# A change to a kernel

A Trainium2 kernel in Tile. Each change is traced through the code before it is run; then its result is given, and at the end why.

## The inputs

From the reference program:

~~~python
D_MODEL = 1024
BATCH = 1
SEQ = 512
DEPTH = 1
D_MIX = D_MODEL
DIFF_WIDTH = D_MIX // 2
DIFF_HEADS = 4
DIFF_QK_DIM = 64
DIFF_V_DIM = DIFF_WIDTH // DIFF_HEADS
NSA_WIDTH = D_MIX - DIFF_WIDTH
NSA_HEADS = 8
NSA_HEAD_DIM = NSA_WIDTH // NSA_HEADS
NSA_KV_HEADS = 2
NSA_GROUP = NSA_HEADS // NSA_KV_HEADS
CMP_BLOCK = 32
CMP_STRIDE = 16
CMP_HIDDEN = 256
SEL_BLOCK = 64
SEL_TOPK = 8
N_LOCAL_BLOCKS = 2
FORCE_BONUS = 1000.0
WINDOW = 512
Q_BLOCK = 128
SEL_Q_BLOCK = 32
RMS_EPS = 1e-6
NEG_BIG = -1e30
COL_DIFF_Q = DIFF_HEADS * 2 * DIFF_QK_DIM
COL_DIFF_K = DIFF_HEADS * 2 * DIFF_QK_DIM
COL_DIFF_V = DIFF_WIDTH
COL_DIFF_Z = DIFF_WIDTH
COL_NSA_Q = NSA_WIDTH
COL_NSA_KV = 6 * NSA_KV_HEADS * NSA_HEAD_DIM
COL_NSA_Z = NSA_WIDTH
COL_NSA_GATE = 3 * NSA_HEADS
IN_COLS = COL_DIFF_Q + COL_DIFF_K + COL_DIFF_V + COL_DIFF_Z + COL_NSA_Q + COL_NSA_KV + COL_NSA_Z + COL_NSA_GATE
D_CONV = 512
CONV_K = 3
N_HEADS = 8
HEAD_DIM = 64
D_ATTN = N_HEADS * HEAD_DIM
N_IDX_HEADS = 8
def setup_inputs(seed=0):
    out = dict(first_inputs(seed))
    for name, value in second_inputs(seed + 1).items():
        if name != "x":
            out[name + "_2"] = value
    return out
def setup_inputs(seed=0):
    import zlib
    import numpy as np
    out = dict(_drawn_inputs(seed))
    spreads = {}
    factors = {'norm_g': 2.673,
     'diff_q_norm_g': 4.71,
     'diff_k_norm_g': 5.756,
     'diff_lambda_q1': 34.09,
     'diff_lambda_k2': 3.112,
     'diff_subln_g': 4.824,
     'nsa_q_norm_g': 8.0,
     'nsa_k_norm_g': 8.0,
     'cmp_pos': 3.667,
     'cmp_b1': 8.0,
     'g_mix_2': 2.696,
     'b_gate_2': 8.0,
     'g_ffn_2': 11.792,
     'g_final_2': 7.745,
     'rel_bias_2': 3.434}
    for name, (base, spread) in spreads.items():
        noise = np.random.default_rng([zlib.crc32(name.encode()), seed]).standard_normal(out[name].shape)
        drawn = base * np.exp(spread * noise) if base else spread * noise
        out[name] = __import__('jax').numpy.asarray(drawn.astype(out[name].dtype))
    for name, factor in factors.items():
        out[name] = (out[name] * factor).astype(out[name].dtype)
    return out
~~~

## The kernel

This version passes the check below. Parts that the changes do not touch are left out, as marked.

~~~python
import contextlib
import heapq
import math
import concourse.bass as bass
import concourse.tile as tile
from concourse import mybir
from concourse.masks import make_identity
F32 = mybir.dt.float32
F32R = mybir.dt.float32r
AF = mybir.ActivationFunctionType
OP = mybir.AluOpType
AX = mybir.AxisListType.X
P = 128
T = 512
NT = 4
D = 1024
EPS = 1e-6
NEG = -1e30
TAKEN = -3e38
D_FF = 2816
LAG1, LAG2, DEPTH, AHEAD = 12000, 4000, 8, 2
LAG = {"hid": 6000, "qr": 7500, "kr": 4000, "q": 6000, "k": 11000, "nk": 9500, "i": 6500, "h": 8000, "pc": 7500, "od": 4000, "or": 3000}
FILL = {"b": 900, "c0": 1200, "c1": 2800, "d0": 2000, "d1": 2000, "d2": 500, "d3": 100, "i": 1100, "n0": 1000, "n1": 600, "n2": 1000, "n3": 5100, "t": 1900}
WAHEAD, LOADS, DNS = 3, 6, 4000.0
RAWS = 2
KF = ("11", "21")
SEQ = "d0 d1 n0 n1 n2 d2 d3 n3"
DRAIN = True
CMPAT = 1
ORDER = "dk0 dQ0 kvc dv0 nQ0:01 nkv0:01 dz nkv1 nz nQ1 dQ1 dk1 dv1"
POOL = {"s": 3, "d": 0, "n": 1, "i": 2, "t": 3, "b": 1, "f": 1}
WARM = 24
XP = 2
SPLITS = 3000
BOTH = 0
TAIL = {"d": 1, "n": 0, "b": 2, "c": 0}
BUFS = {"k8": 13, "k4": 13, "kf": 3, "k2": 19, "kh": 4, "sm": 28}
def span(i):
    return (i + 1) * P
class Kernel:
    def __init__(self, tc, pool, psum, dram, h):
        self.tc = tc
        self.nc = tc.nc
        self.pool = pool
        self.psum = psum
        self.dram = dram
        self.h = h
        self.clock = 0.0
        self.pending = []
        self.tails = []
        self.serial = 0
        self.queue = []
        self.after = None
        self.busy = False
        self.done = set()
        self.units = []
        self.raws = {}
        self.parts = {}
        self.loaded = 0
        self.split = 0
        self.taken = 0
        self.phase = "s"
        self.credit = 0.0
        self.filling = False
    def t(self, cls, shape, dt=F32, name="w"):
        return self.pool.tile(shape, dt, name=name, tag=cls, bufs=BUFS[cls])
    def const(self, shape, name, dt=F32):
        return self.pool.tile(shape, dt, name=name, tag="c_" + name, bufs=1)
    def ps(self, shape, dt=F32, name="ps"):
        return self.psum.tile(shape, dt, name=name, tag="ps", bufs=8)
    def spend(self, ns):
        self.clock += ns
        if self.busy:
            return
        self.busy = True
        while self.pending and self.pending[0][0] <= self.clock:
            fn = heapq.heappop(self.pending)[3]
            fn()
        self.busy = False
    def advance(self):
        self.spend(max(0.0, self.pending[0][0] - self.clock))
    def defer(self, ns, fn, tag=None):
        heapq.heappush(self.pending, (self.clock + ns, self.serial, tag, fn))
        self.serial += 1
    def flush(self, tag=None):
        was, self.busy = self.busy, True
        while True:
            due = [e for e in self.pending if tag is None or e[2] == tag]
            if not due:
                break
            e = min(due, key=lambda e: e[:2])
            self.pending.remove(e)
            heapq.heapify(self.pending)
            e[3]()
        self.busy = was
    def drain(self, tag=None):
        while any(tag is None or e[2] == tag for e in self.pending):
            if not self.step():
                self.advance()
    def dense(self, tag, gen):
        self.queue.append((tag, gen, self.after))
    def step(self):
        while self.queue:
            tag, gen, after = self.queue[0]
            if after is not None and after not in self.done:
                return False
            try:
                next(gen)
                return True
            except StopIteration:
                self.queue.pop(0)
                self.done.add(tag)
        return False
    def later(self, fn, keep):
        self.tails.append(fn)
        while len(self.tails) > keep:
            self.tails.pop(0)()
        return fn
    def settle(self, fn=None):
        while self.tails if fn is None else fn in self.tails:
            self.tails.pop(0)()
    def fill(self, ns):
        self.credit = min(self.credit + ns, ns + 1300)
        while self.credit > 0 and self.queue:
            self.filling = True
            went = self.step()
            self.filling = False
            if not went:
                break
    def ensure(self, *tags):
        for tag in tags:
            while tag not in self.done:
                assert self.step() or tag in self.done, tag
            self.drain(tag) if DRAIN else self.flush(tag)
    def mm(self, out, lhsT, rhs, start, stop):
        self.nc.tensor.matmul(out, lhsT, rhs, start=start, stop=stop, skip_group_check=True)
        n = 1
        for s in rhs.shape[1:]:
            n *= s
        four = rhs.dtype == F32
        self.cost = getattr(self, "cost", 0.0) + (max(n * 1.68, 214.0) if four else max(n, 256) * 0.42)
    def mm3(self, out, a, b, start, stop):
        (ah, al), (bh, bl) = a, b
        self.mm(out, ah, bh, start, False)
        self.mm(out, ah, bl, False, False)
        self.mm(out, al, bh, False, stop)
    def tr(self, out, in_, ident):
        self.nc.tensor.transpose(out, in_, ident)
        self.cost = getattr(self, "cost", 0.0) + (56.0 if in_.dtype == F32R else 109.0)
    def tick(self):
        c, self.cost = getattr(self, "cost", 0.0), 0.0
        if self.filling and not self.busy:
            self.credit -= c
        self.spend(c)
    def unit(self, srcs, nk, n, cls="k4", ns=5160.0):
        self.units.append((srcs, nk, n, cls, ns))
    def _load(self):
        srcs, nk, n, cls, _ = self.units[self.loaded]
        raw = self.t(cls, [P, nk, n], F32, "raw")
        for c0, ap in srcs:
            self.nc.sync.dma_start(raw[:, :, c0:c0 + ap.shape[-1]], ap)
        self.raws[self.loaded] = raw
        self.loaded += 1
    def _split(self):
        _, nk, n, cls, _ = self.units[self.split]
        raw = self.raws.pop(self.split)
        hi = self.t(cls, [P, nk, n], F32R, "whi")
        lo = self.t(cls, [P, nk, n], F32R, "wlo")
        self.nc.scalar.copy(hi, raw)
        every = POOL[self.phase]
        (self.nc.gpsimd if every and self.split and self.split % every == 0 else self.nc.vector).tensor_tensor(
            lo, raw, hi.bitcast(F32), op=OP.subtract)
        self.parts[self.split] = (hi, lo)
        self.split += 1
    def prefetch(self, ahead):
        while self.loaded < min(max(self.taken, self.split) + ahead, len(self.units)):
            self._load()
    def take(self):
        j = self.taken
        self.taken += 1
        self.prefetch(RAWS)
        while self.split < len(self.units) and (
                self.split <= j or sum(u[4] for u in self.units[j + 1:self.split]) < SPLITS):
            if self.split >= self.loaded:
# ... lines 185 to 190 left out
def krows(w, k0, nk, c0, n):
    return w[k0 * P:(k0 + nk) * P, c0:c0 + n].rearrange("(k p) n -> p k n", p=P)
def parts_of(total, step):
    out, k = [], 0
    while k < total:
        out.append((k, min(step, total - k)))
        k += step
    return out
def buckets():
    import numpy as np
    n = np.arange(512)
    large = 16 + (np.log(np.maximum(n, 1).astype(np.float32) / np.float32(16))
                  / np.float32(math.log(128 / 16)) * np.float32(16)).astype(np.int32)
    return np.where(n < 16, n, np.minimum(large, 31))
def build(tc, pool, psum, dram, h):
    nc = tc.nc
    K = Kernel(tc, pool, psum, dram, h)
    t, ps, defer, tick = K.t, K.ps, K.defer, K.tick
    V, A, G = nc.vector, nc.scalar, nc.gpsimd
# ... lines 210 to 217 left out
        def __missing__(self, name):
            self[name] = MAKE[name]()
            return self[name]
    S, MAKE = Lazy(), {}
    def copy(eng, o, i):
        if eng is A:
            A.copy(o, i)
        else:
            eng.tensor_copy(o, i)
    def sm(n=8, name="s"):
        return t("sm", [P, n], F32, name)
    def f32(ap):
        return ap.bitcast(F32)
    def bcast(ap, n):
        return bass.AP(tensor=ap.tensor, offset=ap.offset, ap=[[0, P]] + list(ap.ap))
    def gen_ii(tag, lhs, w, cols, n, parts, evac, packed=True, wr=None, beside=(), cls="k4", ns=5160.0):
        for k0, nk in parts:
            srcs, c = [], 0
# ... lines 236 to 239 left out
            for piece in beside:
                piece.load()
        per = 2 if packed else 1
        def gen():
            banks = None
            for pi, (k0, nk) in enumerate(parts):
# ... lines 246 to 249 left out
                for tt in range(NT):
                    a, bank = tt % per, banks[tt // per]
                    for k in range(nk):
                        K.mm3(bank[:, a, :], lhs(k0 + k, tt), (wh[:, k, :], wl[:, k, :]),
                              pi == 0 and k == 0 and a == 0, last and k == nk - 1)
                    if last and a == per - 1:
                        evac(tt - a, per, bank)
                    tick()
# ... lines 258 to 262 left out
    def gen_i(tag, rhs, w, tiles, evac, nk=8, base=0):
# ... lines 264 to 268 left out
        def gen():
            for grp in groups:
                wh, wl = K.take()
                for gi, m in enumerate(grp):
                    o = ps([P, T], name="acc")
                    for k in range(nk):
                        a = (wh[:, k, gi * P:(gi + 1) * P], wl[:, k, gi * P:(gi + 1) * P])
                        K.mm3(o, a, rhs(k), k == 0, k == nk - 1)
                        if k % 2 and k < nk - 1:
                            tick()
                            yield
# ... lines 280 to 282 left out
        K.dense(tag, gen())
    def gen_tt(tag, lhs, w, nk, evac, per=1, cls="k4"):
        blocks = parts_of(nk, per)
        for k0, n in blocks:
# ... lines 287 to 303 left out
    def rms_rows(halves, gB, both=False):
        ss, r = sm(2), sm(1)
        xn = [t("k2", [P, T], F32, "xn") for _ in range(2)]
        for c, a in enumerate(halves):
            junk = t("k2", [P, T], F32, "junk")
            A.activation(junk, a, AF.Square, scale=1.0 / 32.0, accum_out=ss[:, c:c + 1])
        if both:
            (G if both == 2 else V).tensor_tensor(xn[1], halves[1], gB[:, T:], op=OP.mult)
        G.tensor_scalar(r, ss[:, 0:1], ss[:, 1:2], EPS, op0=OP.add, op1=OP.add)
        G.tensor_tensor(r, r, mhalf, op=OP.pow)
        V.scalar_tensor_tensor(xn[0], halves[0], r, gB[:, :T], op0=OP.mult, op1=OP.mult)
        if both:
            A.activation(xn[1], xn[1], AF.Copy, scale=r)
        else:
            V.scalar_tensor_tensor(xn[1], halves[1], r, gB[:, T:], op0=OP.mult, op1=OP.mult)
        return xn
    def new_hT():
        return [[t("k8", [P, 4, T], F32R, "hT") for _ in range(2)] for _ in range(2)]
    def put_hT(xn, tt, hT):
        for b in range(2):
            pt = ps([P, 4, P], name="pt")
            for k in range(4):
                K.tr(pt[:, k, :], xn[b][:, k * P:(k + 1) * P], identF)
            s = slice(tt * P, (tt + 1) * P)
            A.copy(hT[0][b][:, :, s], pt)
            V.tensor_sub(hT[1][b][:, :, s], pt, f32(hT[0][b][:, :, s]))
        tick()
    def lhs_of(name):
        def f(k, tt):
            a = S[name]
            if K.pending:
                K.flush((name, tt))
            s = slice(tt * P, (tt + 1) * P)
            return a[0][k // 4][:, k % 4, s], a[1][k // 4][:, k % 4, s]
        return f
    def rhs_of(name):
        def f(k):
            a = S[name]
            for tt in range(NT if K.pending else 0):
                K.flush((name, tt))
            return a[0][k // 4][:, k % 4, :], a[1][k // 4][:, k % 4, :]
        return f
    xin = [t("kf" if tt < 3 else "k4", [P, D], F32, "xt") for tt in range(NT)]
    gB1 = t("k4", [P, D], F32, "gB")
    def x_load(tt):
        for c in range(XP):
            a = slice(c * D // XP, (c + 1) * D // XP)
            (nc.scalar if tt == 1 else nc.sync).dma_start(xin[tt][:, a], x[tt * P:(tt + 1) * P, a])
# ... lines 352 to 366 left out
    NV = 65
    maskc = K.const([P, T], "maskc")
    DM = K.const([P, T], "DM")
# ... lines 370 to 374 left out
    rel_rows = dram.tile([8, 640], F32, name="rel_rows")
    rel_all = dram.tile([8, P, 640], F32, name="rel_all")
    vec = K.const([P, NV], "vec")
    GD = K.const([P, 64], "GD")
    GN = K.const([P, 3, 64], "GN")
    c01 = K.const([P, 2], "c01")
    def constants():
# ... lines 382 to 394 left out
        for c, nm in enumerate(("q1", "k1", "q2", "k2")):
# ... lines 396 to 405 left out
        V.tensor_scalar(maskc, dist, 0.0, NEG, op0=OP.is_gt, op1=OP.mult)
# ... lines 407 to 409 left out
        V.tensor_scalar(cmask, cmask, 0.0, NEG, op0=OP.is_gt, op1=OP.mult)
        V.tensor_scalar(rowok, rowok, 31.0, None, op0=OP.is_ge)
# ... lines 412 to 414 left out
        lj = t("k2", [P, 2, 64], F32, "junk")
        ls = sm(2)
        for c in range(2):
            V.tensor_tensor_reduce(out=lj[:, c, :], in0=lmb[:, 2 * c, :], in1=lmb[:, 2 * c + 1, :], scale=1.0,
                                   scalar=0.0, op0=OP.mult, op1=OP.add, accum_out=ls[:, c:c + 1])
        le = sm(2)
        A.activation(le, ls, AF.Exp)
        V.memset(c01[:, 0:1], 1.0)
        V.scalar_tensor_tensor(c01[:, 1:2], le[:, 1:2], -(0.8 - 0.6), le[:, 0:1], op0=OP.add, op1=OP.subtract)
    def relative_rows():
        nc.sync.dma_start(rbT, h["rel_bias_2"].rearrange("b h -> h b"))
        rel = t("k4", [P, 640], F32, "rel")[0:8]
        G.memset(rel, 0.0)
        bk = buckets()
        a = 0
        while a < 512:
            b = a
            while b < 512 and bk[b] == bk[a]:
                b += 1
            G.tensor_copy(rel[:, 512 - b:512 - a], rbT[:, int(bk[a]):int(bk[a]) + 1].to_broadcast([8, b - a]))
# ... lines 435 to 438 left out
    def head_rms(view, n):
        sq = t("k2", [P, n, 64], F32, "sq")
        A.activation(sq, view, AF.Square, scale=0.125)
        ss = sm(8)
        V.tensor_reduce(ss[:, :n], sq, axis=AX, op=OP.add)
        V.tensor_scalar(ss[:, :n], ss[:, :n], EPS, None, op0=OP.add)
        r = sm(8)
        G.tensor_tensor(r[:, :n], ss[:, :n], mhalf.to_broadcast([P, n]), op=OP.pow)
        return r
    def cls(n):
        return "k4" if n > 4 else "k2"
    def pair_split(src, n):
        q = t(cls(n), [P, n, 2, 64], F32R, "qs")
        A.copy(q[:, :, 0, :], src)
        V.tensor_sub(q[:, :, 1, :], src, f32(q[:, :, 0, :]))
        return q
    def dup_split(kn, n):
        kh = t(cls(n), [P, n, 2, 64], F32R, "kh")
        kl = t(cls(n), [P, n, 2, 64], F32R, "kl")
        b = kn[:, :, None, :].to_broadcast([P, n, 2, 64])
        A.copy(kh, b)
        V.tensor_sub(kl, b, f32(kh))
        return kh, kl
    def heads_T(src, n, t0, put, wait, tag):
        def go():
            for a in range(n):
                for eng, dst, srcs in put(a):
                    pt = ps([P, len(srcs), P], F32R, name="pt")
                    for c, s in enumerate(srcs):
                        K.tr(pt[:, c, :], s.rearrange("p l d -> p (l d)"), identR)
                    copy(eng, dst[:, :, (t0 + a) * P:(t0 + a + 1) * P], f32(pt))
            tick()
        defer(wait, go, tag)
# ... lines 472 to 479 left out
            def go():
                V.tensor_mul(r[:, :m], r[:, :m], qsc[:, qrow, 0:n].rearrange("p a c -> p (a c)"))
                qn = t("k2", [P, m, 64], F32, "qn")
                V.tensor_tensor(qn, view, r[:, :m, None].to_broadcast([P, m, 64]), op=OP.mult)
                qs = pair_split(qn, m)
                heads_T(qs, n, t0, lambda a: [(A, S[dst], [qs[:, 4 * a + c] for c in range(4)])], LAG["q"], dst)
            defer(LAG["qr"], go, dst)
        return evac
    def dk_evac(u):
        def evac(t0, n, bank):
            view = bank.rearrange("p a (c d) -> p (a c) d", d=64)
            r = head_rms(view, 8)
            R = t("k2", [P, 8, 64], F32, "R")
            G.tensor_tensor(R, GD[:, None, :].to_broadcast([P, 8, 64]), r[:, :, None].to_broadcast([P, 8, 64]),
                            op=OP.mult)
            def go():
                kn = t("k2", [P, 8, 64], F32, "kn")
                V.tensor_tensor(kn, view, R, op=OP.mult)
                kh, kl = dup_split(kn, 8)
                heads_T(None, n, t0, lambda a: [(A, S["dKd%d" % u], [kh[:, 4 * a + c] for c in range(4)]),
                                                (V, S["dKl%d" % u], [kl[:, 4 * a + c] for c in range(4)])],
                        LAG["k"], "dk%d" % u)
            defer(LAG["kr"], go, "dk%d" % u)
        return evac
    def dv_evac(u):
        def evac(t0, n, bank):
            d = S["dV%d" % u]
            A.copy(d[:, 0, t0:t0 + 2, :], bank)
            V.tensor_sub(d[:, 1, t0:t0 + 2, :], bank, f32(d[:, 0, t0:t0 + 2, :]))
        return evac
    def ng_evac(tt, bank):
        ex = sm(24)
        A.activation(ex, bank[:, 0, 256:280], AF.Exp, scale=-1.0)
        V.tensor_scalar(ex, ex, 1.0, None, op0=OP.add)
        V.reciprocal(gates[:, tt, :], ex)
    def softmax_rows(sc, bias, scale, n, z):
        p = t("k2", [P, T], F32, "p")
        nm = sm(1)
        V.tensor_tensor_reduce(out=p[:, :n], in0=sc[:, :n], in1=bias, scale=-scale, scalar=3e38,
                               op0=OP.add, op1=OP.min, accum_out=nm)
        S["exp"] = A.activation(p[:, :n], p[:, :n], AF.Exp, scale=-1.0, bias=nm, accum_out=z).ins
        return p
    def new_PT():
        return ([t("k4", [P, 2, T], F32R, "PTa") for _ in range(2)],
                [t("k2", [P, 2, 256], F32R, "PTb") for _ in range(2)])
    def probs_T(p, i, PT):
        pt = ps([P, i + 1, P], name="pt")
        for kt in range(i + 1):
            K.tr(pt[:, kt, :], p[:, kt * P:(kt + 1) * P], identF)
        m = min(i + 1, 2)
        pieces = [(pt[:, 0:m], [a[:, 0:m, i * P:(i + 1) * P] for a in PT[0]])]
        if i >= 2:
            pieces.append((pt[:, 2:i + 1], [a[:, 0:i - 1, (i - 2) * P:(i - 1) * P] for a in PT[1]]))
        for src, (dh, dl) in pieces:
            A.copy(dh, src)
            V.tensor_sub(dl, src, f32(dh))
        tick()
    def pv(o, PT, vals, first, last):
        for kt in range(NT):
            b = [a[:, kt, kt * P:] for a in PT[0]] if kt < 2 else [a[:, kt - 2, (kt - 2) * P:] for a in PT[1]]
            K.mm3(o[:, kt * P:], vals(kt), b, first and kt == 0, last and kt == NT - 1)
        tick()
    def pv_pair(o, PT, vals, first, last):
        for kt in range(NT):
            v = vals(kt)
            for c in range(2):
                b = PT[0][c][:, kt, kt * P:] if kt < 2 else PT[1][c][:, kt - 2, (kt - 2) * P:]
                K.mm(o[:, kt * P:], v, b, first and kt == 0 and c == 0, last and kt == NT - 1 and c == 1)
        tick()
    def fold(dst, o):
        low = t("k2", [P, T], F32, "low")
        A.copy(low[0:64], o[64:P])
        V.tensor_tensor(dst, o[0:64], low[0:64], op=OP.add)
    def scores(q, kd, kl, n):
        sc = ps([P, n], name="sc")
        K.mm(sc, q, kd[:, :n], True, False)
        K.mm(sc, q, kl[:, :n], False, True)
        return sc
    flight = [0]
    def enter():
        while flight[0] >= DEPTH:
            K.advance()
        flight[0] += 1
    def silu(name):
        if name + "s" not in S:
            z = S[name + "s"] = S[name]
            A.activation(z, z, AF.Silu)
            if name == "dz":
                for hd in range(4):
                    G.tensor_scalar(z[:, hd, :], z[:, hd, :], vec[:, 28:29], 0.8, op0=OP.mult, op1=OP.mult)
        return S[name]
    held, spread_heads = [], [0]
# ... lines 572 to 619 left out
            def tail(z=z, pp=pp, n=n):
                rz = sm(2)
                V.reciprocal(rz, z)
                V.tensor_mul(rz, rz, c01)
                G.tensor_scalar(pp[1][:, :n], pp[1][:, :n], rz[:, 1:2], 1.0, op0=OP.mult, op1=OP.mult)
                V.scalar_tensor_tensor(pp[0][:, :n], pp[0][:, :n], rz[:, 0:1], pp[1][:, :n], op0=OP.mult, op1=OP.add)
            K.later(tail, TAIL["d"])
            def go(i=i, p=pp[0], tail=tail):
                K.settle(tail)
                flight[0] -= 1
                if i == 0:
                    st["PT"] = new_PT()
                probs_T(p, i, st["PT"])
                if i == NT - 1:
                    defer(LAG2, finish, "diff")
# ... lines 635 to 641 left out
        for nm in ("dQ%d", "dKd%d", "dKl%d", "nQ%d", "nK%d"):
            MAKE[nm % u] = lambda: t("k8", [P, 4, T], F32R, "qk")
        MAKE["dV%d" % u] = lambda: t("k8", [P, 2, 4, 256], F32R, "dV")
    for nm in ("dz", "nz"):
        MAKE[nm] = lambda: t("k8", [P, 4, T], F32, "z")
    def z_evac(name, m0):
        def evac(m, o):
            A.copy(S[name][:, m - m0, :], o)
        return evac
    def nv_make():
        return t("k4", [P, 2, 4, P], F32R, "nV")
    def nkv_evac(g):
        MAKE["nV%d" % g] = nv_make
        def evac(t0, n, bank):
            kv = bank.rearrange("p a (b v d) -> p (a b) v d", v=2, d=64)
            r = head_rms(kv[:, :, 0, :], 4)
            R = t("k2", [P, 2, 2, 64], F32, "R")
# ... lines 659 to 665 left out
            def go():
                kn = t("k2", [P, 4, 64], F32, "kn")
                V.tensor_tensor(kn, kv[:, :, 0, :], R.rearrange("p a b d -> p (a b) d"), op=OP.mult)
                kh, kl = dup_split(kn, 4)
                heads_T(None, n, t0, lambda a: [(A, S["nK%d" % g], [kh[:, 2 * a], kh[:, 2 * a + 1],
                                                                   kl[:, 2 * a], kl[:, 2 * a + 1]])],
                        LAG["nk"], "nkv%d" % g)
            defer(LAG["kr"], go, "nkv%d" % g)
        return evac
    KC = K.const([P, 64], "KC")
    def cmp_evac(m, o):
# ... lines 677 to 683 left out
        def go():
            Af = t("k4", [P, 16, 2, 32], F32, "Af")
            G.memset(Af[:, :, :, 31:32], 0.0)
            for c in range(2):
                ev = X2[c].rearrange("p (c b l) -> p l b c", b=8, l=2)[:, 0]
                for a in range(2):
                    pos = vec[:, 33 + 16 * v + 8 * a:33 + 16 * v + 8 * a + 8]
                    G.tensor_tensor(Af[:, 8 * a:8 * a + 8, c, 0:31], ev[:, :, a:a + 31],
                                    pos[:, :, None].to_broadcast([P, 8, 31]), op=OP.add)
            At = t("k8", [P, 16, 2, 64], F32R, "At")
            Am = Af.rearrange("p m h c -> p m (h c)")
            A.copy(At[:, :, 0, :], Am)
# ... lines 696 to 698 left out
    class Compress:
        def __init__(self, v):
            self.v, self.loaded, self.k0 = v, 0, 0
        def load(self):
            if self.loaded < 16:
                K.unit([(0, krows(cw1[self.v], self.loaded, 4, 0, 256))], 4, 256, ns=860.0)
                self.loaded += 4
        def step(self):
# ... lines 707 to 719 left out
            if self.k0 == 16:
                H = t("k2", [P, 256], F32, "H")
                A.copy(H, self.bank)
                def go():
                    pt = ps([P, 2, P], name="pt")
                    hid = t("kh", [P, 2, 64], F32, "hid")
                    tmp = t("kh", [P, 2, 64], F32, "tmp")
                    for k in range(2):
                        K.tr(pt[:, k, :], H[:, k * P:(k + 1) * P], identF)
# ... lines 729 to 738 left out
    def cmp_finish():
        for v in range(2):
# ... lines 741 to 745 left out
            if v == 0:
                junk = t("kh", [P, 64], F32, "junk")
                ss = sm(1)
                A.activation(junk[0:64], pr, AF.Square, scale=0.125, accum_out=ss[0:64])
                V.tensor_scalar(ss[0:64], ss[0:64], EPS, None, op0=OP.add)
                r = sm(1)
                G.tensor_tensor(r[0:64], ss[0:64], mhalf[0:64], op=OP.pow)
                kn = t("kh", [P, 64], F32, "kn")
                V.tensor_scalar(kn[0:64], pr, r[0:64], None, op0=OP.mult)
                kd = t("kh", [P, 2, 64], F32, "kd")
                V.tensor_tensor(kd[0:64], kn[0:64, None, :].to_broadcast([64, 2, 64]),
                                GN[0:64, 0:1, :].to_broadcast([64, 2, 64]), op=OP.mult)
                def go(kd=kd):
                    pk = ps([P, 64], name="pt")
                    K.tr(pk, kd[0:64].rearrange("p a d -> p (a d)"), identF[0:64, 0:64])
                    A.copy(KC, pk)
                    tick()
                defer(2500, go, "kc")
            else:
                VBf = t("k2", [P, 8, 64], F32, "VBf")
                G.memset(VBf, 0.0)
                vc = t("kh", [P, 64], F32, "vc")
                A.copy(vc[0:64], pr)
                for g in range(2):
                    for c in range(4):
                        nc.sync.dma_start(VBf[c * 32:(c + 1) * 32, 4 * g + c, :], vc[g * 32:(g + 1) * 32, :])
                def split():
                    VB = t("k4", [P, 8, P], F32R, "VB")
                    A.copy(VB[:, :, 0:64], VBf)
                    V.tensor_sub(VB[:, :, 64:P], VBf, f32(VB[:, :, 0:64]))
                    S["VB"] = VB
                defer(5000, split, "vb")
            tick()
    def cmp_attention(g):
        st = {}
        def rows(tt):
            sc = ps([P, 4, 32], name="sc")
            for c in range(4):
                K.mm(sc[:, c, :], f32(S["nQ%d" % g][:, c, tt * P:(tt + 1) * P]), KC[:, g * 32:(g + 1) * 32],
                     c == 0, c == 3)
            s = t("kh", [P, 4, 32], F32, "ps_c")
            nm, z = sm(4), sm(4)
            for c in range(4):
                V.tensor_tensor_reduce(out=s[:, c, :], in0=sc[:, c, :], in1=cmask[:, tt, :],
# ... lines 790 to 794 left out
            def tail():
                V.reciprocal(z, z)
                V.tensor_mul(z, z, gates[:, tt, 4 * g:4 * g + 4])
                if tt == 0:
                    V.tensor_scalar(z, z, rowok, None, op0=OP.mult)
                G.tensor_tensor(s, s, z[:, :, None].to_broadcast([P, 4, 32]), op=OP.mult)
            K.later(tail, TAIL["c"])
            def go():
                K.settle(tail)
                if tt == 0:
                    st["pc"] = ps([P, 4, P], name="pt")
                K.tr(st["pc"][:, tt, :], s.rearrange("p a c -> p (a c)"), identF)
                if tt == NT - 1:
                    PC = [t("k2", [P, T], F32R, "PC") for _ in range(2)]
                    pc = st["pc"].rearrange("p a b -> p (a b)")
                    A.copy(PC[0], pc)
                    V.tensor_sub(PC[1], pc, f32(PC[0]))
                    S["PC%d" % g] = PC
                tick()
# ... lines 814 to 816 left out
    def nsa_pair(j, fill, beside=None):
        g = j // 2
        st = {}
        def finish(item):
# ... lines 821 to 826 left out
            def close():
                second = "og" in st
                if "rows%d" % g not in K.done or second and "nz" not in K.done:
                    return defer(1000, close, "nsa")
                K.flush("pc%d" % g)
# ... lines 832 to 834 left out
                tick()
                if not second:
                    st["og"] = t("k2", [P, T], F32, "og")
                og = st["og"]
# ... lines 839 to 845 left out
        for item in range(4):
            if beside is not None and item == CMPAT:
                beside()
            hd, br = 2 * j + item // 2, item % 2
            slope = 2.0 ** -(hd + 1)
            c = hd % 4
            for i in range(NT):
                n = span(i)
                enter()
                z = sm(1)
                sc = scores(S["nQ%d" % g][:, c, i * P:(i + 1) * P], S["nK%d" % g][:, br], S["nK%d" % g][:, 2 + br], n)
                p = softmax_rows(sc, DM[:, T - n:], slope, n, z)
                def tail(z=z, p=p, n=n, i=i, hd=hd, br=br):
                    V.reciprocal(z, z)
                    G.tensor_scalar(p[:, :n], p[:, :n], z, gates[:, i, 8 * (br + 1) + hd:8 * (br + 1) + hd + 1],
                                    op0=OP.mult, op1=OP.mult)
                K.later(tail, TAIL["n"])
                def go(i=i, p=p, item=item, tail=tail):
                    K.settle(tail)
                    flight[0] -= 1
                    if i == 0:
                        st[item] = new_PT()
                    probs_T(p, i, st[item])
                    if i == NT - 1:
                        defer(LAG2, lambda item=item: finish(item), "nsa")
                defer(LAG1, go, "nsa")
                tick()
                K.fill(fill)
    MAKE["oTn"] = lambda: [t("k8", [P, 4, T], F32R, "oTn") for _ in range(2)]
    MAKE["oTd"] = lambda: [t("k8", [P, 4, T], F32R, "oTd") for _ in range(2)]
    def oTd_split(hd):
        a = S["oTd"]
        A.copy(a[0][:, hd, :], S["dz"][:, hd, :])
        V.tensor_sub(a[1][:, hd, :], S["dz"][:, hd, :], f32(a[0][:, hd, :]))
    def X_load(src):
        a = [t("k8", [P, NT, T], F32, "X") for _ in range(2)]
        for c in range(2):
            nc.sync.dma_start(a[c], src[:, c * T:(c + 1) * T].rearrange("(a p) n -> p a n", p=P))
        return a
    x1d = dram.tile([T, D], F32, name="x1d")
    MAKE["X"] = lambda: X_load(x)
    def X_store(tt, halves):
        for c in range(2):
            nc.sync.dma_start(x1d[tt * P:(tt + 1) * P, c * T:(c + 1) * T], halves[c])
        if tt == NT - 1:
            S.pop("X")
            MAKE["X"] = lambda: X_load(x1d)
    def pair_lhs(name):
        def f(k, tt):
            s = slice(tt * P, (tt + 1) * P)
            return S[name][0][:, k, s], S[name][1][:, k, s]
        return f
    def add_X(c0):
        def evac(t0, n, bank):
            xs = S["X"][c0 // T][:, t0:t0 + n, c0 % T:c0 % T + 256]
            V.tensor_tensor(xs, bank, xs, op=OP.add)
        return evac
    def add_rows(tt, banks):
        halves = []
        for c in range(2):
            xs = S["X"][c][:, tt, :]
            V.tensor_tensor(xs, banks[c], xs, op=OP.add)
            halves.append(xs)
        return halves
    def gain(name):
        g = t("k4", [P, D], F32, "gB")
        nc.sync.dma_start(g, bcast(h[name][0] if name != "g_final_2" else h[name], D))
        return g
    for nm in ("g_mix_2", "g_ffn_2", "g_final_2"):
        MAKE[nm] = lambda nm=nm: gain(nm)
    def next_norm(gname, tag, store=None):
        def evac(tt, banks):
            halves = add_rows(tt, banks)
            if store is not None:
                store(tt, halves)
            xn = rms_rows(halves, S[gname])
            defer(LAG["h"], lambda: put_hT(xn, tt, S[tag]), (tag, tt))
        return evac
# ... lines 924 to 940 left out
    for nm in ORDER.split():
        nm, _, b = nm.partition(":")
# ... lines 943 to 946 left out
    K.after, nm, k0 = ends[early]
    for c0 in range(0, D, 256):
        gen_ii("%s%d" % (nm, c0), pair_lhs(nm), w_out, [(c0, 256)], 256, [(0, 4)], add_X(c0), wr=k0)
    K.after, nm, k0 = ends[final]
# ... lines 951 to 954 left out
    for u in range(2):
        for nm in ("iQ%d", "bQ%d"):
            MAKE[nm % u] = lambda: t("k8", [P, 4, T], F32R, "qk")
    for nm in ("iK", "bK"):
        MAKE[nm] = lambda: t("k4", [P, 2, T], F32R, "bK")
    def bv_make():
        return t("k2", [P, 4, P], F32R, "bV")
    MAKE["bV"] = bv_make
    def i_evac(u):
        def evac(tt, n, bank):
            qs = pair_split(bank[:, 0, 0:256].rearrange("p (c d) -> p c d", d=64), 4)
            heads_T(None, 1, tt, lambda a: [(A, S["iQ%d" % u], [qs[:, c] for c in range(4)])], LAG["i"], "idx")
            if u == 0:
                kh, kl = dup_split(bank[:, :, 256:320], 1)
                heads_T(None, 1, tt, lambda a: [(V, S["iK"], [kh[:, 0], kl[:, 0]])], LAG["i"], "idx")
            else:
                A.activation(iws[:, tt, :], bank[:, 0, 256:264], AF.Copy, scale=8 ** -0.5 * 64 ** -0.5)
        return evac
    def bq_evac(u):
        def evac(tt, n, bank):
# ... lines 975 to 979 left out
            if u == 0:
                kh, kl = dup_split(bank[:, :, 256:320], 1)
                heads_T(None, 1, tt, lambda a: [(V, S["bK"], [kh[:, 0], kl[:, 0]])], LAG["i"], "bq")
            else:
                v = S["bV"]
                A.copy(v[:, tt, 0:64], bank[:, 0, 256:320])
                V.tensor_sub(v[:, tt, 64:P], bank[:, 0, 256:320], f32(v[:, tt, 0:64]))
        return evac
    MAKE["yc"] = lambda: [t("k8", [P, 4, T], F32R, "yc") for _ in range(2)]
    for c in range(4):
        MAKE["sg%d" % c] = lambda: t("k8", [P, 4, T], F32, "sg")
    def conv_evac(m, o):
        kind, c = m // 4, m % 4
# ... lines 993 to 1010 left out
    def gate_evac(m, o):
        sg = S["sg%d" % (m // 4)][:, m % 4, :]
        if m < 8:
            S["sig"] = A.activation(sg, o, AF.Sigmoid, bias=vec[:, m:m + 1]).ins
        else:
            A.copy(sg, o)
    def ya_evac(m, o):
        sg = S["sg%d" % (m // 4)][:, m % 4, :]
        V.tensor_tensor(sg, o, sg, op=OP.mult)
    MAKE["m"] = lambda: [[t("k8", [P, 4, T], F32R, "mg") for _ in range(2)] for _ in range(2)]
    def yb_evac(m, o):
        mg = t("k2", [P, T], F32, "mg1")
        V.tensor_tensor(mg, o, S["sg%d" % (2 + m // 4)][:, m % 4, :], op=OP.mult)
        G.tensor_tensor(mg, mg, S["sg%d" % (m // 4)][:, m % 4, :], op=OP.add)
        mh, ml = [a[m // 4][:, m % 4, :] for a in S["m"]]
        A.copy(mh, mg)
        V.tensor_sub(ml, mg, f32(mh))
    def rhs4(name):
        def f(k):
            return S[name][0][:, k, :], S[name][1][:, k, :]
        return f
    K.after = None
# ... lines 1033 to 1040 left out
    K.after = "dsa"
    MAKE["at"] = lambda: [t("k8", [P, 4, T], F32R, "at") for _ in range(2)]
    gen_i("yb", rhs4("at"), wb, list(range(8)), yb_evac, nk=4)
    for c0 in range(0, D, 256):
        gen_ii("wo2%d" % c0, lhs_of("m"), w_out2, [(c0, 256)], 256, [(0, 4)], add_X(c0))
    m_lhs = lhs_of("m")
    gen_tt("wo2", lambda k, tt: m_lhs(k + 4, tt), (w_out2, 4), 4, lambda tt, banks: rows_evac(tt, banks))
    K.after = None
    doubles = list(range(11))
    chunks = [(0, 2)] + [(f, 4) for f in range(2, 22, 4)]
    def final_evac(tt, banks):
        halves = add_rows(tt, banks)
        o = rms_rows(halves, S["g_final_2"], True)
        for c in range(2):
            nc.sync.dma_start(out[tt * P:(tt + 1) * P, c * T:(c + 1) * T], o[c])
    def act_make():
        return [t("k8", [P, 4, T], F32R, "act") for _ in range(2)]
    for f0, nf in chunks:
        MAKE["act%d" % f0] = act_make
        lhs = pair_lhs("act%d" % f0)
        K.after = "full%d" % f0
        if f0 + nf < 22:
            for c0 in range(0, D, 256):
                gen_ii("dn%d_%d" % (f0, c0), lhs, wd, [(c0, 256)], 256, parts_of(nf, 2), add_X(c0), wr=f0,
                       cls="k2", ns=DNS)
        else:
            gen_tt("dn", lhs, (wd, f0), nf, final_evac)
    def split_of(src, eng, name, early=False):
        if early:
            both = t("k8", [P, 2, 4, 256], F32R, name + "h")
            hi, lo = both[:, 0], both[:, 1]
        else:
            hi, lo = t("k4", [P, 4, 256], F32R, name + "h"), t("k4", [P, 4, 256], F32R, name + "l")
        A.copy(hi, src)
        eng.tensor_tensor(lo, src, f32(hi), op=OP.subtract)
        return hi, lo
    class Pair:
        def __init__(self, d):
            self.d, self.w, self.b, self.raw = d, {}, {}, None
            self.prepared = 0
        def fetch(self, nm):
            r = t("kf" if nm in KF else "k4", [P, 4, 256], F32, "raw")
            nc.sync.dma_start(r, krows(wg if nm[1] == "1" else wu, 4 * (nm[0] == "2"), 4, self.d * 256, 256))
            return r
        def load(self):
            if self.raw is None:
                self.raw = {nm: self.fetch(nm) for nm in ("11", "21", "12", "22")}
        def begin(self):
            for n, nm in (("1", "11"), ("2", "21")):
                self.w[n] = split_of(self.fetch(nm), V, "w", self.d == 0)
            self.prepared = 2
        def prepare(self, upto):
            steps = ("1", "2", "6", "5", "7", "4", "3")
            self.load()
            R = self.raw
            while self.prepared <= upto and self.prepared < 7:
                n = steps[self.prepared]
                if n == "1":
                    src = R["11"]
                elif n == "2":
                    src = R["21"]
                elif n == "6":
                    self.t1, self.t2 = [t("k4", [P, 4, 256], F32, "sum") for _ in range(2)]
                    V.tensor_tensor(self.t1, R["12"], R["11"], op=OP.subtract)
                    V.tensor_tensor(self.t2, R["22"], self.t1, op=OP.subtract)
                    src = self.t2
                elif n == "5":
                    src = self.t1
                elif n == "7":
                    V.tensor_tensor(R["12"], R["12"], R["22"], op=OP.subtract)
                    src = R["12"]
                elif n == "4":
                    V.tensor_tensor(R["21"], R["21"], self.t2, op=OP.subtract)
                    src = R["21"]
                else:
                    src = R["22"]
                self.w[n] = split_of(src, V, "w")
                self.prepared += 1
        def product(self, n, bank, first):
            wh, wl = self.w.pop(n)
            a = S["hA" + {"1": "11", "2": "12", "3": "S4", "4": "22", "5": "S1", "6": "S2", "7": "S3"}[n]]
            for f in range(2):
                for k in range(4):
                    s = slice(f * P, (f + 1) * P)
                    K.mm3(bank[:, f, :], (wh[:, k, s], wl[:, k, s]), (a[:, 0, k, :], a[:, 1, k, :]),
                          first and f == 0 and k == 0, True)
            tick()
        def keep(self, bank):
            s = t("k2", [P, 2, 256], F32, "part")
            A.copy(s, bank)
            return s
        def add(self, bank, part):
            s = t("k2", [P, 2, 256], F32, "gu")
            V.tensor_tensor(s, bank, part, op=OP.add)
            return s
        def close(self, c, gate, up):
            f0 = next(a for a, n in chunks if a <= 2 * self.d < a + n)
            act, r = S["act%d" % f0], 2 * self.d - f0
            sg = gate if c == 0 else t("k2", [P, 2, 256], F32, "sl")
            A.activation(sg, gate, AF.Silu)
            V.tensor_tensor(sg, up, sg, op=OP.mult)
            hi, lo = [a[:, r:r + 2, c * 256:(c + 1) * 256] for a in act]
            A.copy(hi, sg)
            V.tensor_sub(lo, sg, f32(hi))
        def step(self, n):
            b = self.b
            if n in "125":
                b[n] = ps([P, 2, 256], name="acc")
                self.product(n, b[n], True)
            if n == "1":
                self.p1 = self.keep(b["1"])
            elif n == "2":
                self.gate0 = self.add(b["2"], self.p1)
            elif n == "6":
                self.product(n, b["1"], False)
                self.u2 = self.keep(b["1"])
            elif n == "7":
                self.product(n, b["1"], False)
                u3 = self.keep(b["1"])
                self.up1 = self.add(b["5"], u3)
            elif n == "4":
                self.product(n, b["1"], False)
                self.close(1, b["1"], self.up1)
            elif n == "3":
                self.product(n, b["5"], False)
                self.close(0, self.gate0, self.add(b["5"], self.u2))
    for nm in ("11", "12", "22", "S1", "S2", "S3", "S4"):
        MAKE["hA" + nm] = lambda: t("k8", [P, 2, 4, 256], F32R, "hA")
    rows3, sums3 = {}, {}
    pairs = [Pair(d) for d in doubles]
    def put_hA(tt):
        xn, c = rows3[tt], tt % 2
        if tt < 2:
            blocks = [("11", xn[0]), ("12", xn[1])]
        else:
            s = sums3[tt]
            blocks = [("S2", s[1]), ("S1", s[0]), ("S3", s[2]), ("22", xn[1]), ("S4", s[3])]
        for nm, src in blocks:
            pt = ps([P, 4, P], name="pt")
            for k in range(4):
                K.tr(pt[:, k, :], src[:, k * P:(k + 1) * P], identF)
            hi, lo = [S["hA" + nm][:, a, :, c * P:(c + 1) * P] for a in range(2)]
            A.copy(hi, pt)
            V.tensor_sub(lo, pt, f32(hi))
            tick()
    def rows_evac(tt, banks):
        rows3[tt] = rms_rows(add_rows(tt, banks), S["g_ffn_2"])
        defer(LAG["h"] if tt < 2 else 1e9, lambda: put_hA(tt), ("h3", tt))
        if tt < 2:
            pairs[tt].begin()
        else:
            xn, x0 = rows3[tt], rows3[tt - 2]
            s = sums3[tt] = [t("k2", [P, T], F32, "xs") for _ in range(4)]
            V.tensor_tensor(s[0], xn[0], xn[1], op=OP.add)
            V.tensor_tensor(s[1], s[0], x0[0], op=OP.subtract)
            V.tensor_tensor(s[2], xn[0], x0[0], op=OP.subtract)
            V.tensor_tensor(s[3], x0[1], s[1], op=OP.subtract)
    def feed_forward():
        plan = [(0, "1"), (0, "2"), (1, "1"), (1, "2"), (0, "6"), (0, "5"), (0, "7"), (1, "6"), (0, "4"), (0, "3"),
                (1, "5"), (1, "7"), (2, "1"), (1, "4"), (1, "3")]
        for d in doubles[2:]:
            plan += [(d, n) for n in "2657"] + ([(d + 1, "1")] if d + 1 < 11 else []) + [(d, "4"), (d, "3")]
        need = [(d, "1265743".index(n)) for d, n in plan]
        start, lead = plan.index((0, "3")) + 1, plan.index((2, "3")) + 1
        due = [0.0] * start + [16.0 * (j + 1 - start) / (lead - start) for j in range(start, lead)]
        due += [16.0 + 16.0 * (j + 1 - lead) / 7 for j in range(lead, len(plan))]
        for tt in range(2):
            K.flush(("h3", tt))
        went = 0
        for j, (d, n) in enumerate(plan):
            for tt, at in ((2, 2), (3, 4)):
                if j == at:
                    K.flush(("h3", tt))
            for a in range(j, min(j + WAHEAD, len(plan))):
                pairs[need[a][0]].prepare(need[a][1])
            for a in range(j, min(j + LOADS, len(plan))) if j > 1 else ():
                pairs[plan[a][0]].load()
            if n not in "12":
                for tt in range(2, NT):
                    K.flush(("h3", tt))
            pairs[d].step(n)
            if n == "3":
                K.done.update("full%d" % f0 for f0, nf in chunks if f0 + nf == 2 * d + 2 and d < 10)
            while went < int(due[j] + 1e-6) and K.step():
                went += 1
        K.done.add("full18")
    K.prefetch(1)
    x_load(2)
    K.prefetch(2)
    x_load(3)
    K.prefetch(3)
    for tt in range(NT):
        halves = [xin[tt][:, 0:T], xin[tt][:, T:D]]
        xn = rms_rows(halves, gB1, BOTH)
        if tt == 0:
            K._split()
        put_hT(xn, tt, S["hT"])
        if tt:
            K.step()
    constants()
    K.ensure("dQ0", "dk0")
    def compressed(g):
        if g == 0:
            K.ensure(*[b.split(":")[0] for b in ORDER.split() if ":" in b])
            K.drain("hid")
            K.drain("kc")
        rows = cmp_attention(g)
        for tt in range(NT):
            rows(tt)
            K.fill(FILL["c%d" % g])
        K.done.add("rows%d" % g)
    needs = {"d0": ("dQ0", "dk0"), "d2": ("dQ1", "dk1"), "n0": ("nQ0", "nkv0"), "n2": ("nQ1", "nkv1")}
    jobs = SEQ.split()
    left = [job for job in jobs if job[0] == early]
    for job in jobs:
        kind, c = job[0], int(job[1])
        K.ensure(*needs.get(job, ()))
        K.phase = kind
        if kind == "d":
            diff_head(c, FILL[job])
        else:
            nsa_pair(c, FILL[job], None if c % 2 else lambda: compressed(c // 2))
# ... lines 1263 to 1274 left out
    def index_scores(i, fill):
        n = span(i)
        acc = t("k2", [P, T], F32, "acc")
        for hd in range(8):
            sc = scores(S["iQ%d" % (hd // 4)][:, hd % 4, i * P:(i + 1) * P], S["iK"][:, 0], S["iK"][:, 1], n)
            r = t("k2", [P, T], F32, "r")
            A.activation(r[:, :n], sc, AF.Relu)
            V.scalar_tensor_tensor(acc[:, :n], r[:, :n], iws[:, i, hd:hd + 1],
                                   maskc[:, T - n:] if hd == 0 else acc[:, :n], op0=OP.mult, op1=OP.add)
            tick()
            K.fill(fill)
        return acc
    def top_mask(i, acc, fill):
        n = span(i)
        for _ in range(16):
            m8 = sm(8)
            V.max(m8, acc[:, :n])
            V.match_replace(acc[:, :n], m8, acc[:, :n], TAKEN)
            K.fill(fill)
        V.tensor_scalar(S["M"][:, i - 1, :n], acc[:, :n], TAKEN, NEG, op0=OP.not_equal, op1=OP.mult)
    MAKE["M"] = lambda: t("k8", [P, 3, T], F32, "M")
    dsa_steps = [(hd, i) for hd in range(8) for i in range(NT)]
    bias = {}
    def dsa_bias(k):
        if k >= len(dsa_steps):
            return
        hd, i = dsa_steps[k]
        n = span(i)
        if i == 0:
            S["tb"] = t("k2", [P, T], F32, "tb")
            nc.sync.dma_start(S["tb"], bass.AP(tensor=rel_all.tensor, offset=rel_all.offset + hd * P * 640 + 127,
                                               ap=[[639, P], [1, T]]))
        bias[k] = t("k2", [P, T], F32, "bm")
        G.tensor_tensor(bias[k][:, :n], S["tb"][:, T - n:],
                        maskc[:, T - n:] if i == 0 else S["M"][:, i - 1, :n], op=OP.add)
    def dsa_head(hd, fill):
        st = {}
        def finish():
            e = hd % 2
            o = ps([P, T], name="o")
            pv_pair(o, st["PT"], lambda kt: S["bV"][:, kt, :], True, True)
            if e == 0:
                S["ob"] = t("k2", [P, T], F32, "ob")
            fold(S["ob"][64 * e:64 * e + 64], o)
            if e:
                S["last"] = A.copy(S["at"][0][:, hd // 2, :], S["ob"]).ins
                V.tensor_sub(S["at"][1][:, hd // 2, :], S["ob"], f32(S["at"][0][:, hd // 2, :]))
        for i in range(NT):
            n = span(i)
            enter()
            k = NT * hd + i
            dsa_bias(k + AHEAD)
            z = sm(1)
            sc = scores(S["bQ%d" % (hd // 4)][:, hd % 4, i * P:(i + 1) * P], S["bK"][:, 0], S["bK"][:, 1], n)
            with tc.issue_after(S["sig"]):
                p = softmax_rows(sc, bias.pop(k)[:, :n], 1.0, n, z)
            def tail(z=z, p=p, n=n):
                V.reciprocal(z, z)
                G.tensor_scalar(p[:, :n], p[:, :n], z, 1.0, op0=OP.mult, op1=OP.mult)
            K.later(tail, TAIL["b"])
            def go(i=i, p=p, tail=tail):
                K.settle(tail)
                flight[0] -= 1
                if i == 0:
                    st["PT"] = new_PT()
                probs_T(p, i, st["PT"])
                if i == NT - 1:
                    defer(LAG2, finish)
# ... lines 1343 to 1371 left out
NAMES = [
# ... lines 1373 to 1377 left out
def emit(tc, h, stage="all"):
    with tc.tile_pool(name="sb", bufs=1) as pool, \
            tc.tile_pool(name="ps", bufs=1, space=bass.MemoryType.PSUM) as psum, \
            tc.tile_pool(name="dr", bufs=1, space=bass.MemoryType.DRAM) as dram, \
            contextlib.nullcontext():
        build(tc, pool, psum, dram, h)
def kernel(**inputs):
# ... lines 1385 to 1389 left out
    for name in NAMES:
        a = np.ascontiguousarray(inputs[name])
        arrays["in_" + name] = a
        h[name] = nc.dram_tensor("in_" + name, a.shape, mybir.dt.from_np(a.dtype), kind="ExternalInput").ap()
    h["out"] = nc.dram_tensor("out_0", (1, T, D), F32, kind="ExternalOutput").ap()
# ... lines 1395 to 1399 left out
~~~

## The check

Each version is built for the chip and then run in the instruction-level simulator with its race detector on. The run must end, and the outputs must be finite and agree with the reference within bounds. A version can fail by a data race, a semaphore race, a deadlock, NaN or inf, wrong values, a read of memory that it has not written, or a refusal by the build. The simulator fills memory that was never written with NaN and refuses most reads of bytes that still belong to an earlier tile. Tile gives a tile its slot at its first write; tiles of one tag take their slots in the order in which the code first writes them, while other ready work may be reordered; a deadlock over slots is found when the kernel is built.

## Change 1, to the kernel above

~~~diff
--- before.py
+++ after.py
@@ -34,7 +34,7 @@
 SPLITS = 3000
 BOTH = 0
 TAIL = {"d": 1, "n": 0, "b": 2, "c": 0}
-BUFS = {"k8": 13, "k4": 13, "kf": 3, "k2": 19, "kh": 4, "sm": 28}
+BUFS = {"k8": 12, "k4": 15, "kf": 3, "k2": 19, "kh": 4, "sm": 28}
 def span(i):
     return (i + 1) * P
 class Kernel:
@@ -1087,10 +1087,12 @@
                 self.raw = {nm: self.fetch(nm) for nm in ("11", "21", "12", "22")}
         def begin(self):
             for n, nm in (("1", "11"), ("2", "21")):
-                self.w[n] = split_of(self.fetch(nm), V, "w", self.d == 0)
+                self.w[n] = split_of(self.fetch(nm), V, "w", self.d != 1)
             self.prepared = 2
         def prepare(self, upto):
             steps = ("1", "2", "6", "5", "7", "4", "3")
+            if self.prepared > upto:
+                return
             self.load()
             R = self.raw
             while self.prepared <= upto and self.prepared < 7:
@@ -1187,7 +1189,8 @@
         rows3[tt] = rms_rows(add_rows(tt, banks), S["g_ffn_2"])
         defer(LAG["h"] if tt < 2 else 1e9, lambda: put_hA(tt), ("h3", tt))
         if tt < 2:
-            pairs[tt].begin()
+            for p in ((0, 2), (1,))[tt]:
+                pairs[p].begin()
         else:
             xn, x0 = rows3[tt], rows3[tt - 2]
             s = sums3[tt] = [t("k2", [P, T], F32, "xs") for _ in range(4)]
@@ -1196,10 +1199,10 @@
             V.tensor_tensor(s[2], xn[0], x0[0], op=OP.subtract)
             V.tensor_tensor(s[3], x0[1], s[1], op=OP.subtract)
     def feed_forward():
-        plan = [(0, "1"), (0, "2"), (1, "1"), (1, "2"), (0, "6"), (0, "5"), (0, "7"), (1, "6"), (0, "4"), (0, "3"),
-                (1, "5"), (1, "7"), (2, "1"), (1, "4"), (1, "3")]
+        plan = [(0, "1"), (0, "2"), (2, "1"), (2, "2"), (1, "1"), (1, "2"), (0, "6"), (0, "5"), (0, "7"), (1, "6"),
+                (0, "4"), (0, "3"), (1, "5"), (1, "7"), (1, "4"), (1, "3")]
         for d in doubles[2:]:
-            plan += [(d, n) for n in "2657"] + ([(d + 1, "1")] if d + 1 < 11 else []) + [(d, "4"), (d, "3")]
+            plan += [(d, n) for n in "2657"[d == 2:]] + ([(d + 1, "1")] if d + 1 < 11 else []) + [(d, "4"), (d, "3")]
         need = [(d, "1265743".index(n)) for d, n in plan]
         start, lead = plan.index((0, "3")) + 1, plan.index((2, "3")) + 1
         due = [0.0] * start + [16.0 * (j + 1 - start) / (lead - start) for j in range(start, lead)]
@@ -1208,7 +1211,7 @@
             K.flush(("h3", tt))
         went = 0
         for j, (d, n) in enumerate(plan):
-            for tt, at in ((2, 2), (3, 4)):
+            for tt, at in ((2, 4), (3, 6)):
                 if j == at:
                     K.flush(("h3", tt))
             for a in range(j, min(j + WAHEAD, len(plan))):
~~~

### Trace

**Step 1. The diff, hunk by hunk.**
- `BUFS`: `k8` goes from 13 to 12 and `k4` from 13 to 15. `kf` stays at 3.
- `begin`: the flag becomes `self.d != 1`, so pairs 0 and 2 split into `k8` tiles and pair 1 into `k4` tiles.
- `prepare`: a new `if self.prepared > upto: return` stands before `self.load()`.
- `rows_evac`: tt 0 begins pairs 0 and 2, and tt 1 begins pair 1.
- `plan`: (2,"1") and (2,"2") move to places 2 and 3, and pair 2 later runs only "657" before (3,"1"), "4", "3".
- The flushes of ("h3", 2) and ("h3", 3) move from j = 2, 4 to j = 4, 6.

**Step 2. Space.** A `k8` tile [P,4,512] in fp32 is 4·512·4 = 8192 B per partition. A `k4` tile is 4096 B. The change is −8192 + 2·4096 = 0 B, so the total is that of the passing code. An early split [P,2,4,256] is 8192 B and fits its tag.

**Step 3. Does the early `k8` split overflow 12 slots?** While wo2 runs, m holds at most 4, X 2, pair 0 two and pair 2 two, which makes at most 10. hA11 and hA12 bring it to at most 12. The five remaining hA tiles come from `put_hA(2)` and `put_hA(3)`, deferred by 1e9 and flushed at j = 4 and 6. By j = 4 the four steps (0,"1"), (0,"2"), (2,"1"), (2,"2") have popped all four early weights, and m has had its last read in wo2. Then X 2 + hA 7 = 9. This fits.

**Step 4. `k8` with the act tiles.** At (1,"4"), j = 14, `act2` is first written while dn0 still reads `act0`: 2 + 7 + 2 + 2 = 13 against 12. Is that a cycle? The thirteenth tile, the low half of act2, waits for dn0's reads of act0. Those come later in the code but do not need act2, and no other `k8` tile is first written between them. The blocked low-half subtractions hold up to four `k2` tiles out of 19. Other ready work may move ahead, so this is tight but the printed lines do not prove a cycle. The body of `gen_ii` is partly left out, so it stays open.

**Step 5. Products of pair 2.** (2,"1") reads hA11 and (2,"2") reads hA12, both flushed before the loop. `b["1"]` of pair 2 is kept as `p1`, and the bank stays in `b["1"]` for the later "6", "7" and "4". `product("6", b["1"], False)` adds onto it, as the method intends. How many PSUM tiles are open? Pair 0 holds b1 and b5, pair 1 holds b1 and b5, and pair 2 holds b1. The temporary b2 and the `pt` or dn banks come beside these. That is five long-lived banks out of 8, leaving three. The arithmetic order is not disturbed.

**Step 6. Who loads the raw weights now, and when?** `begin` calls `self.fetch` directly and leaves `self.raw` as None. Indices of the new plan: 0 (0,"1"), 1 (0,"2"), 2 (2,"1"), 3 (2,"2"), 4 (1,"1"), 5 (1,"2"), 6 (0,"6"), 7 (0,"5"), 8 (0,"7"), 9 (1,"6").
- j = 0: `prepare` runs for a = 0, 1, 2 with upto 0, 1, 0. Every pair has `prepared = 2`, so each call returns before `self.load()`. The load loop is empty, since `j > 1` is false.
- j = 1: a = 1, 2, 3 all return in the same way.
- j = 2: a = 2, 3, 4 all return. Then the load loop covers a = 2..7, meeting pairs 2, 2, 1, 1, 0, 0.

So the first loads come in the order pair 2, pair 1, pair 0. In the old code, `prepare` at j = 0 called `load()` for pair 0 first.

**Step 7. `kf` slots under that order.** `fetch` uses `kf` for "11" and "21", and `load` goes through "11", "21", "12", "22". Write p2.11 for the "11" raw of pair 2. The first writes of tag `kf` are p2.11, p2.21, p1.11, p1.21, p0.11, p0.21. The raws that `begin` fetched are free once their splits have run. There are 3 slots:
- p2.11, p2.21 and p1.11 take all three.
- p1.21 waits for one of them, and p0.11 stands behind p1.21.

What releases the three? With `prepared = 2`, steps "1" and "2" do not read them.
- p2.11 is read only by `V.tensor_tensor(self.t1, R["12"], R["11"], ...)` in step "6" of pair 2.
- p2.21 is read only in step "4" of pair 2.
- p1.11 is read only by the `t1` line in step "6" of pair 1.

**Step 8. Can pair 1's `t1` run before pair 0's?** `t1` is a `k4` tile. Pair 0 reaches "6" at j = 4 (a = 6). Pair 1 reaches it at j = 7 (a = 9), and pair 2 later still. First writes within a tag keep code order, so p1.t1 and p2.t1 get no slot before p0.t1 is written. The write of p0.t1 reads p0.11, which has no slot. The chain is:
- p0.t1 needs p0.11.
- p0.11 follows p1.21 in `kf`.
- p1.21 needs the release of p1.11, p2.11 or p2.21.
- Those need p1.t1, p2.t1, or step "4" of pair 2, which itself reads pair 2's `t2`, made from p2.t1.
- p1.t1 and p2.t1 follow p0.t1 in `k4`.

This closes a cycle.

**Step 9. Do the two extra `k4` slots open it?** No. The wait is on first-write order and on 3 `kf` slots, not on the number of `k4` slots. Moving other ready work does not help either, since every reader that could free a `kf` slot descends from a later `t1`. In the old order p0.11 and p0.21 came first, p1.11 took the third slot, and p0.t1 freed p0.11 for p1.21, so no cycle stood there.

**Step 10. Remaining places.** `due` uses `plan.index`, and both (0,"3") and (2,"3") exist. `"2657"[d == 2:]` slices from True = 1 for pair 2 and from 0 for the rest. Every pair still gets its seven products once. No operand is new in kind, and Tile sets all semaphores.

**Step 11. Weighing.** The `kf`/`k4` cycle follows from printed lines and holds on every schedule that keeps first-write order within a tag. The tight `k8` count is only possible trouble and comes later. The forecast is a deadlock over slots, found when the kernel is built.

Verdict before the run: it deadlocks (chance of passing: 5 in 100).

### Result

The version deadlocked.

~~~text
DeadlockException: Deadlock detected!
Tile raw_8657 (needed by I-8658, InstDMACopy from kernel.py::1083) is waiting for a slot of tag 'kf' of pool 'sb' (bufs=3); all of that tag's slots are held by raw_8647, raw_8649, raw_8655.
If the tiles on a line above must be live at the same time, raise bufs= for their tag or give some of them another tag.
  line 1398, in kernel: with tile.TileContext(nc, schedule_with_timeline_sim=True) as tc:
~~~

## Trying a fix

Steps 6 to 8 found this fault. The message names kf, bufs=3: the waiting raw_8657 fits pair 1's "21" raw, and the holders raw_8647, raw_8649 and raw_8655 fit pair 2's "11" and "21" and pair 1's "11". Pair 0 must be loaded first.

~~~diff
--- before.py
+++ after.py
@@ -1218,5 +1218,6 @@
                 pairs[need[a][0]].prepare(need[a][1])
             for a in range(j, min(j + LOADS, len(plan))) if j > 1 else ():
-                pairs[plan[a][0]].load()
+                if pairs[need[a][0]].prepared <= need[a][1]:
+                    pairs[need[a][0]].load()
             if n not in "12":
                 for tt in range(2, NT):
~~~

Products prepared by begin no longer cause a load, so pair 0 loads at j = 2, pair 1 at j = 4 and pair 2 at j = 11. The first t1 then frees the slot that pair 1's "21" needs. The k4 count peaks near 12 of 15. The remaining risk is k8: act2 makes thirteen against 12, but its low half waits only for dn0, which does not need it, and k2 has room for the held tiles. Chance of passing: 77 in 100.

The patched version passed the check.

The build and the simulator run passed; the patched version was not run on a chip. The patch cures the order of the loads for the check and keeps every hunk. It gives up the loads of pairs 1 and 2 at j = 2, which now come at j = 4 and j = 11.

"Pair 0 must be loaded first" is too strong: with pair 1's "11" and "21" ahead, pair 0's "11" still gets the third `kf` slot.

## Why change 1 failed

The rule is the stated one: tiles of one tag are first written in code order, so a tile that waits for a slot also holds back those behind it. The cycle needs pair 0's "11" to stand fourth or later in `kf`, behind raws whose readers come after pair 0's `t1`. Before the change, `prepare` at j = 0 loaded pair 0 before any other raws of `load`, so its "11" always had a slot.

On a chip. The build stops while the instructions are being ordered, so no program exists and nothing reaches a chip.

The trace in hindsight. Steps 6 to 8 decided it: the skipped `load()`, the pair order 2, 1, 0, and the chain through pair 0's `t1`. Step 9 holds too, since `kf` is 3 in both versions.

Step 5 is false in "That is five long-lived banks out of 8, leaving three". Pair 1's "5" is at j = 12, after pair 0's "4" at j = 10 and "3" at j = 11. The most at once is four (pair 0's two, pair 1's and pair 2's `b["1"]`), leaving four.

Step 4's doubt, 13 `k8` tiles against 12, rested partly on the left-out body of `gen_ii`. The patched version keeps 12 slots and passed, so that count closes no cycle there.

To carry over. When a change alters the order of first writes, as here where a prefetch call returns early, list the first writes of each small tag in the new order. Check that the consumer which must run first gets its tile before tiles held for later consumers fill the slots.
